# A change to a kernel

A Trainium2 kernel in Tile. Each change is traced through the code before it is run; then its result is given, and at the end why.

## The inputs

From the reference program:

~~~python
D_MODEL = 2048
BATCH = 1
SEQ = 128
DEPTH = 2
DEC_BATCH = 1
DEC_SEQ = 256
PAST_LEN = 128
GRID_W = 64
HEAD_DIM = 128
N_Q_HEADS = 8
N_KV_HEADS = 2
Q_PER_KV = N_Q_HEADS // N_KV_HEADS
ATT_WIDTH = N_Q_HEADS * HEAD_DIM
KV_WIDTH = N_KV_HEADS * HEAD_DIM
CONV_WIDTH = D_MODEL - ATT_WIDTH
CONF_WIDTH = 31
SHORT_WIDTH = 3
WINDOW = 128
Q_BLOCK = 128
ROPE_THETA = 10000.0
EPS = 1e-6
NEG_INF = -1e30
IN0 = 3 * CONV_WIDTH + 2 * ATT_WIDTH + 2 * KV_WIDTH
IN1 = 4 * CONV_WIDTH + 2 * ATT_WIDTH + 2 * KV_WIDTH
kernel_name = "hybrid_dit_prefix_context_step"
_drawn_inputs = setup_inputs
def setup_inputs(seed: int = 0) -> dict:
    key = jax.random.key(seed)
    ks = iter(jax.random.split(key, 40))
    f32 = jnp.float32
    def nrm(shape, scale):
        return jax.random.normal(next(ks), shape, f32) * scale
    def gain(n):
        return 1.0 + nrm((n,), 0.02)
    d = D_MODEL
    kv_shape = (DEC_BATCH, PAST_LEN, N_KV_HEADS, HEAD_DIM)
    return {
        "x_prompt": nrm((BATCH, SEQ, d), 1.0),
        "x_sample": nrm((DEC_BATCH, DEC_SEQ, d), 1.0),
        "cache_k0": nrm(kv_shape, 1.0),
        "cache_v0": nrm(kv_shape, 1.0),
        "cache_k1": nrm(kv_shape, 1.0),
        "cache_v1": nrm(kv_shape, 1.0),
        "c": nrm((DEC_BATCH, d), 1.0),
        "c_ctx": nrm((d,), 1.0),
        "mod_w0": nrm((d, 3 * d), 0.5 * d ** -0.5),
        "mod_b0": nrm((3 * d,), 0.01),
        "norm_g0": gain(d),
        "w_in0": nrm((d, IN0), d ** -0.5),
        "conv_w0": nrm((CONF_WIDTH, CONV_WIDTH), CONF_WIDTH ** -0.5),
        "conv_b0": nrm((CONV_WIDTH,), 0.01),
        "ln_g0": gain(CONV_WIDTH),
        "ln_b0": nrm((CONV_WIDTH,), 0.01),
        "q_norm_g0": gain(HEAD_DIM),
        "k_norm_g0": gain(HEAD_DIM),
        "w_out0": nrm((d, d), d ** -0.5),
        "mod_w1": nrm((d, 3 * d), 0.5 * d ** -0.5),
        "mod_b1": nrm((3 * d,), 0.01),
        "norm_g1": gain(d),
        "w_in1": nrm((d, IN1), d ** -0.5),
        "sink1": nrm((N_Q_HEADS,), 0.5),
        "short_w1": nrm((SHORT_WIDTH, CONV_WIDTH), SHORT_WIDTH ** -0.5),
        "w_out1": nrm((d, d), d ** -0.5),
        "final_norm_g": gain(d),
    }
def setup_inputs(seed=0):
    import zlib
    import numpy as np
    out = dict(_drawn_inputs(seed))
    spreads = {}
    factors = {'cache_k0': 8.0,
     'cache_v0': 8.0,
     'cache_k1': 8.0,
     'cache_v1': 6.589,
     'mod_b0': 4.294,
     'norm_g0': 2.989,
     'conv_b0': 8.0,
     'ln_g0': 8.0,
     'ln_b0': 26.677,
     'q_norm_g0': 8.0,
     'k_norm_g0': 2.889,
     'mod_b1': 4.314,
     'norm_g1': 2.85,
     'sink1': 64.0,
     'final_norm_g': 8.547}
    for name, (base, spread) in spreads.items():
        noise = np.random.default_rng([zlib.crc32(name.encode()), seed]).standard_normal(out[name].shape)
        drawn = base * np.exp(spread * noise) if base else spread * noise
        out[name] = __import__('jax').numpy.asarray(drawn.astype(out[name].dtype))
    for name, factor in factors.items():
        out[name] = (out[name] * factor).astype(out[name].dtype)
    return out
~~~

## The kernel

This version passes the check below. Parts that the changes do not touch are left out, as marked.

~~~python
from contextlib import ExitStack, contextmanager
import numpy as np
import concourse.bass as bass
import concourse.bacc as bacc
import concourse.tile as tile
from concourse import mybir
from concourse._compat import with_exitstack
from concourse.bass_utils import run_bass_kernel_spmd
F32 = mybir.dt.float32
F32R = mybir.dt.float32r
AF = mybir.ActivationFunctionType
ALU = mybir.AluOpType
# ... lines 13 to 16 left out
P = 128
D = 2048
KC = D // P
T = 384
TS = T + 2
NT = 3
SEQ = 128
DEC = 256
HD = 128
NH = 8
NKV = 2
CW = 1024
CONF = 31
HALF = CONF // 2
PADW = HALF + SEQ + HALF + DEC + HALF
CVW = PADW - 2 * HALF
# ... lines 33 to 39 stand in the diff
def trunk(ctx: ExitStack, tc: tile.TileContext, d: dict, o: dict):
# ... lines 41 to 47 stand in the diff
    ps_aux = ctx.enter_context(tc.tile_pool(name="ps_aux", bufs=2, space=PSUM))
    ps_gv = ctx.enter_context(tc.tile_pool(name="ps_gv", bufs=1, space=PSUM))
    def aux(name):
        return ps_aux.tile([P, 512], F32, tag="aux", name=name)
    def acc(name):
        return ps_acc.tile([P, 512], F32, tag="acc", name=name)
    ident = const.tile([P, P], F32, name="ident")
    nc.sync.dma_start(ident, d["ident"])
    def rows(tile_, at, start, name):
        src = d[name]
        if len(src.shape) == 2:
            src = src[0]
        n = src.shape[0] // P
        start(tile_[at:at + n, :], src.rearrange("(k p) -> k p", p=P))
        return at + n
    row0 = tmp.tile([96, P], F32, tag="wk", name="row0", bufs=4)
# ... lines 64 to 67 left out
    ones = const.tile([P, P], F32, name="ones")
    nc.vector.memset(ones, 1.0)
    mhalf = const.tile([P, 16], F32, name="mhalf")
    nc.vector.memset(mhalf, -0.5)
    cst = const.tile([P, KC, 32], F32, name="cst")
# ... lines 73 to 90 left out
    def side_load(dst, src):
        ins = nc.gpsimd.dma_start(dst, src).ins
        if order["hold"] is not None:
            tc.add_manual_dep(ins, order["hold"].name, SYNC, reason="side loads wait")
    def vcol(name, i):
        return vecs[name][:, i:i + 1]
    order = {"last": None, "split": None, "hold": None}
    def sync_load(dst, src):
        ins = nc.sync.dma_start(dst, src).ins
        if order["last"] is not None:
            tc.add_manual_dep(ins, order["last"].name, NOSYNC, reason="load order")
        order["last"] = ins
    def load_w(w, k0, nk, f0, nf, raw=None):
        if raw is None:
            raw = wp.tile([P, nk, nf], F32, tag="raw", name="raw")
        sync_load(raw, w[k0 * P:(k0 + nk) * P, f0:f0 + nf].rearrange("(k p) f -> p k f", p=P))
        return raw
    base = tc.cur_priority
    mods = {}
    ring = {"slots": [], "n": 0}
    def ring_slot():
        if not ring["slots"]:
            return None
        ring["n"] += 1
        return ring["slots"][ring["n"] % len(ring["slots"])]
    def gemv_block(w, f0, nf, stat, done):
        nk = 2048 // nf
        st = {}
        def unit(u):
            if u == 0:
                st["ps"] = ps_gv.tile([P, 512], F32, tag="gv", name="gv")
# ... lines 122 to 133 stand in the diff
                nc.scalar.copy(gs[:, :nf], ps[:, :nf])
                done(gs, ps)
        return [lambda u=u: unit(u) for u in range(KC // nk)]
    def mod_tile(layer, part):
        m = const.tile([P, KC, 2], F32, name=f"mod{layer}{part}")
        mods[layer, part] = m
        return m
    def mod_finish(layer, part, sl, parts):
        n = sl.stop - sl.start
        b = vecs[f"mod_b{layer}"][:, 16 * part:16 * part + 16]
        gn = vecs[f"norm_g{layer}"]
        dst = mods[layer, part][:, sl, :]
        if parts is not None:
            nc.vector.tensor_reduce(dst, parts, AX.X, ALU.add)
        bb = b[:, sl].unsqueeze(2).broadcast_to([P, n, 2])
        nc.vector.tensor_tensor(dst, dst, bb, ALU.add)
        if part == 1:
            gg = gn[:, sl].unsqueeze(2).broadcast_to([P, n, 2])
            nc.vector.scalar_tensor_tensor(dst, dst, 1.0, gg, ALU.add, ALU.mult)
    def mod_part(layer, part, widths=(512, 512, 512, 512), f0=0):
        if (layer, part) not in mods:
            mod_tile(layer, part)
        def consume(f0, nf, gs, pc):
            n = nf // P
            for i in range(n):
                nc.tensor.transpose(pc[:, i * P:(i + 1) * P], gs[:, i * P:(i + 1) * P], ident)
            sl = slice(f0 // P, (f0 + nf) // P)
            mod_finish(layer, part, sl, pc[:, :nf].rearrange("p (k g r) -> p k r g", g=4, r=32)[:, :, 0:2, :])
        units = []
        for nf in widths:
            units += gemv_block(d[f"mod_w{layer}"], part * D + f0, nf, cst,
# ... lines 165 to 182 stand in the diff
                    for g in range(2):
                        if k == 0:
                            nc.vector.tensor_scalar(av[:, g], raw[:, i], cst[:, k, g:g + 1], None, ALU.mult)
# ... lines 186 to 191 stand in the diff
                for i in range(4):
                    nc.tensor.transpose(pc[:, i * P:(i + 1) * P], av[:, g, i * P:(i + 1) * P], ident)
# ... lines 194 to 199 stand in the diff
    def bcast_cols(rs, name):
        pb = aux(name)
        for t in range(NT):
            dg = tmp.tile([P, P], F32, tag="diag", name="diag")
            nc.vector.tensor_scalar(dg, ident, rs[:, t:t + 1], None, ALU.mult)
            nc.tensor.matmul(pb[:, t * P:(t + 1) * P], lhsT=ones, rhs=dg, start=True, stop=True)
        rb = tmp.tile([P, T], F32, tag="rb", name="rb", bufs=1)
        nc.scalar.copy(rb, pb[:, :T])
        return rb
    def col_sums(av, name):
        pc = aux(name)
        for t in range(NT):
            nc.tensor.matmul(pc[:, t:t + 1], lhsT=av[:, t * P:(t + 1) * P], rhs=ones[:, :1], start=True, stop=True)
        ss = small.tile([P, NT], F32, tag="ss3", name="ss3")
        nc.vector.tensor_copy(ss, pc[:, :NT])
        return ss
    xT = big.tile([P, KC, T], F32, tag="bigA", name="xT")
    xss = const.tile([P, NT, 8], F32, name="xss")
    def x_piece(i, k0, n):
        xp = big.tile([P, NT, n * P], F32, tag="att", name="xp", bufs=3)
        sync_load(xp[:, 0, :], d["x_prompt"][0, :, k0 * P:(k0 + n) * P])
        sync_load(xp[:, 1:, :], d["x_sample"][0, :, k0 * P:(k0 + n) * P].rearrange("(t p) f -> p t f", p=P))
        for k in range(n):
            px = aux("xt_ps")
            for t in range(NT):
                nc.tensor.transpose(px[:, t * P:(t + 1) * P], xp[:, t, k * P:(k + 1) * P], ident)
            nc.vector.tensor_copy(xT[:, k0 + k, :], px[:, :T])
        for t in range(NT):
            nc.scalar.activation(xp[:, t, :], xp[:, t, :], AF.Square, accum_out=xss[:, t, i:i + 1])
    hhi = big.tile([P, KC, TS], F32R, name="hhi")
    hlo = big.tile([P, KC, TS], F32R, name="hlo")
# ... lines 231 to 247 stand in the diff
    bg = {"rate": 0.0, "due": 0.0}
    def pump():
        bg["due"] += bg["rate"]
        while bg["due"] >= 1.0 - 1e-6 and gemv_q:
            bg["due"] -= 1.0
            gemv_q.pop(0)()
    @contextmanager
# ... lines 255 to 262 left out
    def later(n):
        p = tc.cur_priority
        tc.cur_priority = p + n
        try:
            yield
        finally:
            tc.cur_priority = p + 1
# ... lines 270 to 284 stand in the diff
                    tt = slice(t * P, (t + 1) * P)
                    for n, (x, y) in enumerate(((hhi, hi), (hhi, lo), (hlo, hi))):
                        nc.tensor.matmul(pp[t], lhsT=x[:, k, tt], rhs=y[:, i, :],
                                         start=(k == k_first and n == 0), stop=(k == k_last and n == 2))
    def proj_tok(w, f0, evac, between=None, units=(0, 1, 2, 3), before=None):
        pp = [acc(f"pt{t}") for t in range(NT)]
        for u in units:
            if before:
                before(u)
            tok_unit(pp, w, u, f0, 4 * units[0], 4 * units[-1] + 3)
            if between:
                between()
            else:
                pump()
        for t in range(NT):
            evac(t, pp[t])
# ... lines 301 to 309 stand in the diff
                        fj = slice(j * P, (j + 1) * P)
                        for m, (x, y) in enumerate(((hi, hhi), (hi, hlo), (lo, hhi))):
                            nc.tensor.matmul(pp[j][:, :n], lhsT=x[:, i, fj], rhs=y[:, k, :n],
                                             start=(k == 8 * units[0] and m == 0),
                                             stop=(k == 8 * units[-1] + 7 and m == 2))
                for _ in range(FILL):
                    if fill_q:
                        fill_q.pop(0)()
# ... lines 318 to 338 stand in the diff
                rv = rope[:, 1, t, :].rearrange("p (a b c) -> p a b c", a=2, b=2)
                gv = gqk[:, i, :].rearrange("p (a b c) -> p a b c", a=2, b=2)
                ov = grope[:, i, 1, t, :].rearrange("p (a b c) -> p a b c", a=2, b=2)
                for b in range(2):
                    nc.vector.tensor_tensor(ov[:, :, b, :], rv[:, :, b, :], gv[:, :, 1 - b, :], ALU.mult)
    def rope_apply(dst, src, nh, cos, sin, w):
        cb = cos.unsqueeze(1).broadcast_to([P, nh, HD])
        sv = src.rearrange("p h (a b c) -> p h a b c", a=2, b=2)
        wv = w.rearrange("p h (a b c) -> p h a b c", a=2, b=2)
        nv = sin.rearrange("p (a b c) -> p a b c", a=2, b=2)
        for b in range(2):
            nc.vector.tensor_tensor(wv[:, :, :, b, :], sv[:, :, :, 1 - b, :],
                                    nv[:, :, b, :].unsqueeze(1).broadcast_to([P, nh, 2, 32]), ALU.mult)
        nc.vector.tensor_tensor(dst, src, cb, ALU.mult)
        nc.vector.tensor_tensor(dst, dst, w, ALU.add)
# ... lines 354 to 360 stand in the diff
        for h in range(NKV):
            nc.tensor.transpose(pk[:, h * P:(h + 1) * P], kc[:, h * HD:(h + 1) * HD], ident)
        nc.scalar.copy(kT[:, :, P:2 * P], pk[:, :2 * P].rearrange("p (h c) -> p h c", h=2))
        return kT, v
    def nat_tiles():
        return [big.tile([P, NH + NKV, HD], F32, tag="att", name=f"nat{t}", bufs=3) for t in range(NT)]
    KCOL = (0, 2 * P, 3 * P)
    VSLOT = (0, 2, 3)
    def qkv_tile(layer, t, kT, v, nat, mix, base):
# ... lines 370 to 376 stand in the diff
            nc.vector.tensor_reduce(ss, sq, AX.X, ALU.add)
            rs = small.tile([P, NH + NKV], F32, tag="rs", name="rs")
            rstd_from(rs, ss, NH + NKV, HD)
            nc.vector.tensor_tensor(x, x, rs.unsqueeze(2).broadcast_to([P, NH + NKV, HD]), ALU.mult)
            for i, h0, h1 in ((1, NH, NH + NKV), (0, 0, NH)):
                xx = x[:, h0:h1, :]
                if t == 0:
                    nc.vector.tensor_tensor(xx, xx, gqk[:, i, :].unsqueeze(1).broadcast_to([P, h1 - h0, HD]), ALU.mult)
                else:
                    rope_apply(xx, xx, h1 - h0, grope[:, i, 0, t - 1, :], grope[:, i, 1, t - 1, :], rw[:, h0:h1, :])
        elif t > 0:
            rope_apply(x, x, NH + NKV, rope[:, 0, t - 1, :], rope[:, 1, t - 1, :], rw)
        if t == 0:
            side_load(o[f"new_k{layer}"].rearrange("b s h d -> (b s) h d"), x[:, NH:, :])
            side_load(o[f"new_v{layer}"].rearrange("b s h d -> (b s) (h d)"), v[:, 0, :])
        pk = aux("kT_ps")
        for h in range(NKV):
            nc.tensor.transpose(pk[:, h * P:(h + 1) * P], x[:, NH + h, :], ident)
        nc.scalar.copy(kT[:, :, KCOL[t]:KCOL[t] + P], pk[:, :2 * P].rearrange("p (h c) -> p h c", h=2))
        for q in range(2):
            pq = aux("qT_ps")
            for i in range(4):
                nc.tensor.transpose(pq[:, i * P:(i + 1) * P], x[:, 4 * q + i, :], ident)
            nc.scalar.activation(mix[:, base + 4 * q:base + 4 * q + 4, t * P:(t + 1) * P],
                                 pq.rearrange("p (h c) -> p h c", h=4), AF.Copy, scale=float(HD) ** -0.5)
    def attend(layer, t, kv, kT, v, mix, base):
        nk = 1 if t == 0 else 3
        c0 = 0 if t == 0 else P
        slots = (0,) if t == 0 else (1, 2, 3)
        h0 = base + 4 * kv
        nm = small.tile([P, 4], F32, tag="nm", name="nm")
        den = small.tile([P, 4], F32, tag="den", name="den")
        pr = big.tile([P, 4, 3 * P], F32, tag="att", name="pr", bufs=3)
        for h in range(4):
            ps = aux("s_ps")[:, :nk * P]
            nc.tensor.matmul(ps, lhsT=mix[:, h0 + h, t * P:(t + 1) * P], rhs=kT[:, kv, c0:c0 + nk * P],
# ... lines 413 to 419 stand in the diff
            nc.scalar.activation(pr[:, h, :nk * P], ps, AF.Exp, bias=nm[:, h:h + 1], accum_out=den[:, h:h + 1])
        if layer == 1:
            se = small.tile([P, 4], F32, tag="se", name="se")
            nc.vector.tensor_tensor(se, nm, sink[:, 4 * kv:4 * kv + 4], ALU.add)
            nc.scalar.activation(se, se, AF.Exp)
            nc.vector.tensor_tensor(den, den, se, ALU.add)
        nc.vector.reciprocal(den, den)
        for h in range(4):
            nc.scalar.activation(pr[:, h, :nk * P], pr[:, h, :nk * P], AF.Copy, scale=den[:, h:h + 1])
        pT = big.tile([P, 3, 512], F32, tag="att", name="pT", bufs=3)
        for j in range(nk):
# ... lines 431 to 435 left out
        for j in range(nk):
            nc.tensor.matmul(po, lhsT=v[:, slots[j], kv * HD:(kv + 1) * HD], rhs=pT[:, j, :],
                             start=(j == 0), stop=(j == nk - 1))
        nc.scalar.copy(mix[:, h0:h0 + 4, t * P:(t + 1) * P], po.rearrange("p (h c) -> p h c", h=4))
    def qkv_evacs(v, nat, rs=None):
        def put(dst, ps, t):
            if rs is None:
                nc.scalar.copy(dst, ps)
            else:
                nc.scalar.activation(dst, ps, AF.Copy, scale=rs[:, t:t + 1])
# ... lines 446 to 456 left out
        for g, c0, c1 in GROUPS:
            nc.scalar.activation(out[:, c0:c1], ps[:, c0:c1], func, bias=b[:, g:g + 1])
    def gate_mul(mix, base, bias=False):
        def ev(c):
            def go(j, ps):
# ... lines 462 to 467 left out
                nc.vector.tensor_tensor(m, m, sg, ALU.mult)
            return go
        return ev
    def out_proj(layer, w, mix, units, each=None):
        gate = mods[layer, 2]
        for u in units:
            for k in range(8 * u, 8 * u + 8):
                split(hhi[:, k, :T], hlo[:, k, :T], mix[:, k, :])
        for fb in range(8):
            def ev(j, ps, fb=fb):
                f = 2 * fb + j
                for g, c0, c1 in GROUPS:
                    nc.vector.scalar_tensor_tensor(xT[:, f, c0:c1], ps[:, c0:c1], gate[:, f, g:g + 1], xT[:, f, c0:c1],
                                                   ALU.mult, ALU.add)
                if each:
                    each(f)
            proj_feat(w, 256 * fb, ev, units)
    def square_sum():
        av = tmp.tile([P, T], F32, tag="sacc", name="sacc", bufs=1)
        def each(f):
            if f == 0:
                nc.scalar.activation(av, xT[:, f, :], AF.Square)
            else:
                s = tmp.tile([P, T], F32, tag="wk", bufs=4, name="sqf")
                nc.scalar.activation(s, xT[:, f, :], AF.Square)
                nc.gpsimd.tensor_tensor(av, av, s, ALU.add)
        return av, each
    w0 = d["w_in0"]
# ... lines 496 to 512 stand in the diff
    k0 = 0
    for j, nf in enumerate(widths):
        n = nf // P
        with first():
            x_piece(j, k0, n)
            for _ in range(2048 // (2048 // nf * P)):
# ... lines 519 to 525 stand in the diff
            order["hold"] = order["split"]
    load_vectors()
    load_tables()
    ss0 = small.tile([P, NT], F32, tag="ss3", name="ss0")
    nc.vector.tensor_reduce(ss0, xss[:, :, :len(widths)], AX.X, ALU.add)
    rs0 = const.tile([P, NT], F32, name="rs0")
    rstd_from(rs0, ss0, NT, D)
    rb0 = bcast_cols(rs0, "rb0")
    kT, v = qkv_state(0)
    nat = nat_tiles()
    eq0, eq1, ekv = qkv_evacs(v, nat, rs0)
    for t in range(NT):
        eq0(t, pq[0][t])
        eq1(t, pq[1][t])
    cw = const.tile([P, 8, 34], F32, name="cw")
    for h in range(4):
        crow = tmp.tile([34, 256], F32, tag="cv", name="crow", bufs=2)
        side_load(crow[:31, :], d["conv_w0"][:, 256 * h:256 * h + 256])
        side_load(crow[31:34, :], d["short_w1"][:, 256 * h:256 * h + 256])
# ... lines 545 to 548 left out
    order["hold"] = None
    shift_q = mod_part(0, 0)
    lead = [6, 5, 5, 0]
    def some_shifts():
        with first():
            for _ in range(lead.pop(0)):
                shift_q.pop(0)()
# ... lines 556 to 565 stand in the diff
        for g, ts in ((0, (0,)), (1, (1, 2))):
            nc.tensor.matmul(pb, lhsT=selb[:, g, :], rhs=gs, start=True, stop=True)
            for t in ts:
                if b < 2:
                    x = nat[t][:, 4 * b:4 * b + 4, :]
                    nc.vector.tensor_tensor(x, x, pb.rearrange("p (h c) -> p h c", h=4), ALU.add)
                else:
                    x = nat[t][:, NH:, :]
                    nc.vector.tensor_tensor(x, x, pb[:, :256].rearrange("p (h c) -> p h c", h=2), ALU.add)
                    x = v[:, VSLOT[t], :]
                    nc.vector.tensor_tensor(x, x, pb[:, 256:], ALU.add)
    bias_q = [f for b in range(3) for f in gemv_block(w0, 3072 + 512 * b, 512, sst, lambda gs, ps, b=b: add_bias(b, gs, ps))]
    apad = big.tile([P, 8, PADW], F32, tag="apad", name="apad")
    nc.gpsimd.memset(apad, 0.0)
    def attention0():
        for t in range(NT):
            qkv_tile(0, t, kT, v, nat, mix, 8)
        for t in range(NT):
            for kv in range(NKV):
                attend(0, t, kv, kT, v, mix, 8)
    def conv_steps(c):
        st = {}
        def tap(j):
            if j == 0:
                st["o"] = tmp.tile([P, CVW], F32, tag="cv", name="cv", bufs=2)
                nc.vector.tensor_scalar(st["o"], apad[:, c, 0:CVW], cw[:, c, 0:1], vcol("conv_b0", c), ALU.mult, ALU.add)
            else:
                nc.vector.scalar_tensor_tensor(st["o"], apad[:, c, j:j + CVW], cw[:, c, j:j + 1], st["o"], ALU.mult, ALU.add)
        def done():
            nc.scalar.copy(apad[:, c, 0:SEQ], st["o"][:, 0:SEQ])
# ... lines 596 to 602 stand in the diff
            sg = tmp.tile([P, T], F32, tag="wk", bufs=4, name="sgb")
            biased(sg, ps, AF.Sigmoid, shift_bias(ps))
            sgs.append(sg)
        def ev_ga(j, ps, sgs=sgs, fb=fb):
            c = 2 * fb + j
            b = shift_bias(ps)
            for g, c0, c1 in GROUPS:
                p0 = HALF if g == 0 else HALF + S0
                nc.vector.scalar_tensor_tensor(apad[:, c, p0:p0 + c1 - c0], ps[:, c0:c1], b[:, g:g + 1], sgs[j][:, c0:c1],
                                               ALU.add, ALU.mult)
            with later(LATER):
                for f in conv_steps(c):
                    f()
        proj_feat(w0, 1024 + 256 * fb, ev_gb, n=TS)
# ... lines 617 to 624 stand in the diff
        for c in range(2, 8):
            nc.gpsimd.tensor_tensor(av, av, apad[:, c, :T], ALU.add)
        pm = aux("mean")
        nc.tensor.matmul(pm[:, :T], lhsT=ones, rhs=av, start=True, stop=True)
        ln["m"] = tmp.tile([P, T], F32, tag="rb", name="mean", bufs=1)
        nc.scalar.activation(ln["m"], pm[:, :T], AF.Copy, scale=1.0 / CW)
    def ln_center(c):
        nc.vector.tensor_tensor(apad[:, c, :T], apad[:, c, :T], ln["m"], ALU.subtract)
        if c == 0:
            ln["v"] = tmp.tile([P, T], F32, tag="sacc", name="lvar", bufs=1)
            nc.scalar.activation(ln["v"], apad[:, c, :T], AF.Square)
        else:
            s = tmp.tile([P, T], F32, tag="wk", bufs=4, name="sql")
            nc.scalar.activation(s, apad[:, c, :T], AF.Square)
            nc.gpsimd.tensor_tensor(ln["v"], ln["v"], s, ALU.add)
    def ln_rstd():
        ss = col_sums(ln["v"], "lnv")
        rs = small.tile([P, NT], F32, tag="rs3", name="rsl")
        rstd_from(rs, ss, NT, CW)
        ln["r"] = bcast_cols(rs, "rbl")
# ... lines 645 to 650 stand in the diff
    ln_rstd()
    for c in range(8):
        ln_out(c)
    for fb in range(4):
        def ev_a(j, ps, fb=fb):
            biased(mix[:, 2 * fb + j, :], ps, AF.Silu, shift_bias(ps))
        proj_feat(w0, 2048 + 256 * fb, ev_a, n=TS)
    evb = gate_mul(mix, 8, bias=True)
    for fb in range(4):
# ... lines 660 to 670 stand in the diff
    drain(gemv_q)
    for k in range(8):
        make_h(1, k)
    split(hhi[:, :, T:], hlo[:, :, T:], mods[1, 0])
    ss1 = col_sums(av, "ss1")
    rs1 = small.tile([P, NT], F32, tag="rs3", name="rs1")
    rstd_from(rs1, ss1, NT, D)
    rb1 = bcast_cols(rs1, "rb1")
    mix = big.tile([P, KC, T], F32, tag="bigB", name="mix1")
    w1 = d["w_in1"]
    kT, v = qkv_state(1)
    epad = big.tile([P, 8, PADW], F32, tag="apad", name="epad")
    nc.gpsimd.memset(epad, 0.0)
    def short_conv(c):
        e = epad[:, c, :]
        b = HALF - 1
        cv = tmp.tile([P, CVW], F32, tag="cv", name="cv1", bufs=2)
        nc.vector.tensor_scalar(cv, e[:, b:b + CVW], cw[:, c, 31:32], None, ALU.mult)
        nc.vector.scalar_tensor_tensor(cv, e[:, b + 1:b + 1 + CVW], cw[:, c, 32:33], cv, ALU.mult, ALU.add)
        for g, c0, c1 in GROUPS:
            f0 = 0 if g == 0 else S0
            nc.vector.scalar_tensor_tensor(mix[:, 8 + c, c0:c1], e[:, b + 2 + f0:b + 2 + f0 + c1 - c0], cw[:, c, 33:34],
                                           cv[:, f0:f0 + c1 - c0], ALU.mult, ALU.add)
    def scale_x(dst, k):
        for g, c0, c1 in GROUPS:
            ins = nc.vector.scalar_tensor_tensor(dst[:, c0:c1], xT[:, k, c0:c1], mods[1, 1][:, k, g:g + 1], rb1[:, c0:c1],
                                                 ALU.mult, ALU.mult).ins
            tc.add_manual_dep(ins, order["split"].name, NOSYNC, reason="weights first")
    def shift_split(src, k):
        for g, c0, c1 in GROUPS:
# ... lines 701 to 704 left out
    def conv_pair(fb, free):
        dcs = []
        def ev_dc(j, ps):
            s = tmp.tile([P, T], F32, tag="wk", bufs=4, name="dcs")
            if free:
                b = shift_bias(ps)
                nc.vector.tensor_tensor(s, ps[:, :T], rb1, ALU.mult)
# ... lines 712 to 715 left out
        def ev_dx(j, ps):
            c = 2 * fb + j
            if free:
                b = shift_bias(ps)
                x = tmp.tile([P, T], F32, tag="wk", bufs=4, name="dxs")
                nc.vector.tensor_tensor(x, ps[:, :T], rb1, ALU.mult)
            for g, c0, c1 in GROUPS:
                p0 = HALF if g == 0 else HALF + S0
                e = epad[:, c, p0:p0 + c1 - c0]
                if free:
                    nc.vector.scalar_tensor_tensor(e, x[:, c0:c1], b[:, g:g + 1], dcs[j][:, c0:c1], ALU.add, ALU.mult)
                else:
                    nc.vector.tensor_tensor(e, ps[:, c0:c1], dcs[j][:, c0:c1], ALU.mult)
            short_conv(c)
        kw = dict(units=(1, 0), n=TS) if free else {}
        proj_feat(w1, 3584 + 256 * fb, ev_dc, **kw)
        proj_feat(w1, 4608 + 256 * fb, ev_dx, **kw)
    spare = [big.tile([P, 2, T], F32, tag="att", name="spare", bufs=3) for _ in range(2)]
    order1 = (*range(8, KC), *range(8))
    scaled = {k: spare[k // 2 - 4][:, k % 2, :] if 8 <= k < 12 else mix[:, k, :] for k in order1}
# ... lines 736 to 741 stand in the diff
    proj_tok(w1, 0, eq0, units=late,
             before=lambda u: [shift_split(scaled[k], k) for k in range(4 * u, 4 * u + 4)])
    proj_tok(w1, 512, eq1, units=late)
    proj_tok(w1, 1024, ekv, units=late)
    for t in range(NT):
        qkv_tile(1, t, kT, v, nat, mix, 0)
    for t in range(NT):
        for kv in range(NKV):
# ... lines 750 to 756 stand in the diff
            nc.vector.tensor_tensor(m, ps[:, :T], m, ALU.mult)
        return go
    for fb in range(4):
        proj_feat(w1, 2560 + 256 * fb, ev_db(2 * fb))
# ... lines 761 to 766 stand in the diff
    y = []
    gf = const.tile([P, KC], F32, name="gf")
    frow = tmp.tile([KC, P], F32, tag="diag", name="frow")
    side_load(frow, d["final_norm_g"].rearrange("(k p) -> k p", p=P))
    pg = aux("gfT")
    nc.tensor.transpose(pg[:, :KC], frow, ident[:KC, :KC])
    nc.vector.tensor_copy(gf, pg[:, :KC])
    av, square = square_sum()
    tail = []
    def y_block(q, t, new=aux):
        py = new("y_ps")
        for i in range(4):
            nc.tensor.transpose(py[:, i * P:(i + 1) * P], xT[:, 4 * q + i, t * P:(t + 1) * P], ident)
        return py
    def each(f):
        if not y:
            y.append(big.tile([P, NT, D], F32, tag="bigB", name="y"))
        if f < KC - 2:
            square(f)
        else:
            tail.append(tmp.tile([P, T], F32, tag="wk", bufs=4, name="sqf"))
            nc.scalar.activation(tail[-1], xT[:, f, :], AF.Square)
        nc.vector.tensor_scalar(xT[:, f, :], xT[:, f, :], gf[:, f:f + 1], None, ALU.mult)
# ... lines 790 to 796 stand in the diff
    for n, x in enumerate(tail):
        for t in range(NT):
            nc.tensor.matmul(pc[:, t:t + 1], lhsT=x[:, t * P:(t + 1) * P], rhs=ones[:, :1], start=(n == 0 and t == 0),
                             stop=(n == 2 and t == NT - 1))
    rs2 = small.tile([P, NT], F32, tag="rs3", name="rs2")
    nc.vector.tensor_scalar(rs2, pc[:, :NT], 1.0 / D, EPS, ALU.mult, ALU.add)
    nc.gpsimd.tensor_tensor(rs2, rs2, mhalf[:, :NT], ALU.pow)
    y = y[0]
    def finish(t, c0, c1, src, act):
        dst = o["y_prompt"][0] if t == 0 else o["y_sample"][0, (t - 1) * P:t * P, :]
        if act:
            nc.scalar.activation(y[:, t, c0:c1], src, AF.Copy, scale=rs2[:, t:t + 1])
        else:
            nc.vector.tensor_scalar(y[:, t, c0:c1], src, rs2[:, t:t + 1], None, ALU.mult)
        nc.sync.dma_start(dst[:, c0:c1], y[:, t, c0:c1])
    finish(0, 0, 512, y[:, 0, 0:512], False)
    finish(0, 512, 1536, y[:, 0, 512:1536], False)
    finish(0, 1536, D, y_block(3, 0), True)
    for t in range(1, NT):
# ... lines 816 to 818 left out
_INS = ["x_prompt", "x_sample", "cache_k0", "cache_v0", "cache_k1", "cache_v1", "c", "c_ctx",
        "mod_w0", "mod_b0", "norm_g0", "w_in0", "conv_w0", "conv_b0", "ln_g0", "ln_b0",
        "q_norm_g0", "k_norm_g0", "w_out0", "mod_w1", "mod_b1", "norm_g1", "w_in1", "sink1",
        "short_w1", "w_out1", "final_norm_g"]
_OUTS = [("y_prompt", (1, SEQ, D)), ("y_sample", (1, DEC, D)),
         ("new_k0", (1, SEQ, NKV, HD)), ("new_v0", (1, SEQ, NKV, HD)),
         ("new_k1", (1, SEQ, NKV, HD)), ("new_v1", (1, SEQ, NKV, HD))]
def _tables():
# ... lines 827 to 837 left out
    tri = np.stack([np.where(j <= i, 0.0, -1e30), np.where(j >= i, 0.0, -1e30)], axis=1).astype(f)
# ... lines 839 to 842 left out
    selb = np.repeat(sel[:, :, None], P, axis=2)
# ... lines 844 to 853 left out
    for name, shape in _OUTS:
# ... lines 855 to 859 left out
~~~

## The check

Each version is built for the chip and then run in the instruction-level simulator with its race detector on. The run must end, and the outputs must be finite and agree with the reference within bounds. A version can fail by a data race, a semaphore race, a deadlock, NaN or inf, wrong values, a read of memory that it has not written, or a refusal by the build. The simulator fills memory that was never written with NaN and refuses most reads of bytes that still belong to an earlier tile. Tile gives a tile its slot at its first write; tiles of one tag take their slots in the order in which the code first writes them, while other ready work may be reordered; a deadlock over slots is found when the kernel is built.

## Change 1, to the kernel above

~~~diff
--- before.py
+++ after.py
@@ -33,7 +33,12 @@
 S0 = SEQ + HALF
 EPS = 1e-6
 LATER = 4000
+NRAW = 6
+NHI = 3
+NLO = 3
 FILL = 3
+RA = 1.5
+RB = 1.1
 GRID_W = 64
 GROUPS = ((0, 0, SEQ), (1, SEQ, T))
 @with_exitstack
@@ -41,7 +46,7 @@
     nc = tc.nc
     const = ctx.enter_context(tc.tile_pool(name="const", bufs=1))
     big = ctx.enter_context(tc.tile_pool(name="big", bufs=1))
-    wp = ctx.enter_context(tc.tile_pool(name="wp", bufs=3))
+    wp = ctx.enter_context(tc.tile_pool(name="wp", bufs=NRAW))
     tmp = ctx.enter_context(tc.tile_pool(name="tmp", bufs=2))
     small = ctx.enter_context(tc.tile_pool(name="small", bufs=2))
     ps_acc = ctx.enter_context(tc.tile_pool(name="ps_acc", bufs=5, space=PSUM))
@@ -122,12 +127,14 @@
             ps = st["ps"]
             slot = ring_slot()
             if slot is not None:
-                slot = slot.rearrange("p (k f) -> p k f", f=nf)
-            raw = load_w(w, nk * u, nk, f0, nf, slot)
+                raws = [load_w(w, nk * u, nk, f0, nf, slot.rearrange("p (k f) -> p k f", f=nf))]
+            else:
+                raws = [load_w(w, nk * u + nk // 2 * i, nk // 2, f0, nf) for i in range(2)]
             for i in range(nk):
                 g = i % 4
                 k = nk * u + i
-                nc.tensor.matmul(ps[32 * g:32 * g + 32, :nf], lhsT=stat[:, k, :], rhs=raw[:, i, :],
+                raw = raws[i * len(raws) // nk]
+                nc.tensor.matmul(ps[32 * g:32 * g + 32, :nf], lhsT=stat[:, k, :], rhs=raw[:, i % raw.shape[1], :],
                                  start=(k < 4), stop=(k >= KC - 4))
             if nk * (u + 1) == KC:
                 gs = tmp.tile([P, 512], F32, tag="gs", name="gs", bufs=1)
@@ -165,18 +172,15 @@
                                 lambda gs, ps, f0=f0, nf=nf: consume(f0, nf, gs, ps))
             f0 += nf
         return units
-    def mod_vector(layer, part, blocks):
+    def mod_vector(layer, part, j, av, ring):
         if (layer, part) not in mods:
             mod_tile(layer, part)
         w = d[f"mod_w{layer}"]
-        gt = big.tile([P, 8 * PADW], F32, tag="apad", name="gt")
-        av = gt[:, :1024].rearrange("p (g f) -> p g f", g=2)
-        for j in blocks:
-            f0 = part * D + 512 * j
+        f0 = part * D + 512 * j
+        av = av.rearrange("p (g f) -> p g f", g=2)
+        with later(LATER):
             for u in range(8):
-              with later(LATER):
-                o0 = 1024 * (1 + (8 * j + u) % 2)
-                raw = gt[:, o0:o0 + 1024].rearrange("p (k f) -> p k f", k=2)
+                raw = ring[u % len(ring)].rearrange("p (k f) -> p k f", k=2)
                 side_load(raw, w[2 * u * P:(2 * u + 2) * P, f0:f0 + 512].rearrange("(k p) f -> p k f", p=P))
                 for i in range(2):
                     k = 2 * u + i
@@ -186,6 +190,7 @@
                         else:
                             nc.vector.scalar_tensor_tensor(av[:, g], raw[:, i], cst[:, k, g:g + 1], av[:, g],
                                                            ALU.mult, ALU.add)
+        def done():
             sl = slice(4 * j, 4 * j + 4)
             for g in range(2):
                 pc = ps_gv.tile([P, 512], F32, tag="gv", name="gvt")
@@ -194,6 +199,7 @@
                 nc.vector.tensor_reduce(mods[layer, part][:, sl, g:g + 1], pc.rearrange("p (k c) -> p k c", k=4),
                                         AX.X, ALU.add)
             mod_finish(layer, part, sl, None)
+        return done
     def rstd_from(dst, src, n, mean):
         nc.gpsimd.tensor_scalar(dst, src, 1.0 / mean, EPS, ALU.mult, ALU.add)
         nc.gpsimd.tensor_tensor(dst, dst, mhalf[:, :n], ALU.pow)
@@ -231,17 +237,17 @@
     def split(dst_hi, dst_lo, src):
         nc.scalar.copy(dst_hi, src)
         order["split"] = nc.vector.tensor_tensor(dst_lo, src, dst_hi.bitcast(F32), ALU.subtract).ins
-    def make_h(layer, k, rb=None, shift=False):
-        a, s = mods[layer, 1], mods[layer, 0] if shift else None
+    def make_h(layer, k):
+        for g, c0, c1 in GROUPS:
+            a = mods[layer, 1][:, k, g:g + 1]
+            nc.scalar.activation(hhi[:, k, c0:c1], xT[:, k, c0:c1], AF.Copy, scale=a)
+            nc.vector.scalar_tensor_tensor(hlo[:, k, c0:c1], xT[:, k, c0:c1], a, hhi[:, k, c0:c1].bitcast(F32),
+                                           ALU.mult, ALU.subtract)
+    def make_normed(k, rb):
         h = tmp.tile([P, T], F32, tag="wk", bufs=4, name="h32")
         for g, c0, c1 in GROUPS:
-            if rb is None:
-                nc.vector.tensor_scalar(h[:, c0:c1], xT[:, k, c0:c1], a[:, k, g:g + 1], None, ALU.mult)
-            else:
-                nc.vector.scalar_tensor_tensor(h[:, c0:c1], xT[:, k, c0:c1], a[:, k, g:g + 1], rb[:, c0:c1],
-                                               ALU.mult, ALU.mult)
-            if shift:
-                nc.vector.tensor_scalar(h[:, c0:c1], h[:, c0:c1], s[:, k, g:g + 1], None, ALU.add)
+            nc.vector.scalar_tensor_tensor(h[:, c0:c1], xT[:, k, c0:c1], mods[0, 1][:, k, g:g + 1], rb[:, c0:c1],
+                                           ALU.mult, ALU.mult)
         split(hhi[:, k, :T], hlo[:, k, :T], h)
     gemv_q = []
     fill_q = []
@@ -270,15 +276,15 @@
     def drain(lst):
         while lst:
             lst.pop(0)()
-    def wsplit(raw_half, nk, nf):
-        hi = wp.tile([P, nk, nf], F32R, tag="whi", name="whi", bufs=2)
-        lo = wp.tile([P, nk, nf], F32R, tag="wlo", name="wlo", bufs=2)
-        split(hi, lo, raw_half)
+    def load_split(w, k0, nk, f0, nf):
+        raw = load_w(w, k0, nk, f0, nf)
+        hi = wp.tile([P, nk, nf], F32R, tag="whi", name="whi", bufs=NHI)
+        lo = wp.tile([P, nk, nf], F32R, tag="wlo", name="wlo", bufs=NLO)
+        split(hi, lo, raw)
         return hi, lo
     def tok_unit(pp, w, u, f0, k_first=0, k_last=KC - 1):
-        raw = load_w(w, 4 * u, 4, f0, 512)
         for hf in range(2):
-            hi, lo = wsplit(raw[:, 2 * hf:2 * hf + 2, :], 2, 512)
+            hi, lo = load_split(w, 4 * u + 2 * hf, 2, f0, 512)
             for i in range(2):
                 k = 4 * u + 2 * hf + i
                 for t in range(NT):
@@ -301,9 +307,8 @@
     def proj_feat(w, f0, evac, units=(0, 1), n=T):
         pp = [acc(f"pf{j}") for j in range(2)]
         for u in units:
-            raw = load_w(w, 8 * u, 8, f0, 256)
             for hf in range(2):
-                hi, lo = wsplit(raw[:, 4 * hf:4 * hf + 4, :], 4, 256)
+                hi, lo = load_split(w, 8 * u + 4 * hf, 4, f0, 256)
                 for i in range(4):
                     k = 8 * u + 4 * hf + i
                     for j in range(2):
@@ -318,21 +323,20 @@
             pump()
         for j in range(2):
             evac(j, pp[j])
-    selb = const.tile([P, 2, P], F32, name="selb")
     rope = const.tile([P, 2, 2, HD], F32, name="rope")
-    tri = const.tile([P, 2, P], F32, name="tri")
-    gqk = const.tile([P, 2, HD], F32, name="gqk")
     nsink = const.tile([P, NH], F32, name="nsink")
     sink = const.tile([P, NH], F32, name="sink")
-    grope = const.tile([P, 2, 2, 2, HD], F32, name="grope")
+    tables = {}
     def load_tables():
-        side_load(selb, d["selb"])
         side_load(rope, d["rope"])
-        side_load(tri, d["tri"])
+        side_load(sink, d["sink1"].rearrange("(a f) -> a f", a=1).broadcast_to([P, NH]))
+        nc.vector.tensor_scalar(nsink, sink, -1.0, None, ALU.mult)
+    def gain_tables(room):
+        grope = room[:, 2048:3072].rearrange("p (i s t c) -> p i s t c", i=2, s=2, t=2)
+        gqk = room[:, 1792:2048].rearrange("p (i c) -> p i c", i=2)
+        tables["q"] = (gqk, grope)
         for i, nm in enumerate(("q_norm_g0", "k_norm_g0")):
             side_load(gqk[:, i, :], d[nm].rearrange("(a f) -> a f", a=1).broadcast_to([P, HD]))
-        side_load(sink, d["sink1"].rearrange("(a f) -> a f", a=1).broadcast_to([P, NH]))
-        nc.vector.tensor_scalar(nsink, sink, -1.0, None, ALU.mult)
         for i in range(2):
             for t in range(2):
                 nc.vector.tensor_tensor(grope[:, i, 0, t, :], rope[:, 0, t, :], gqk[:, i, :], ALU.mult)
@@ -354,7 +358,7 @@
     def qkv_state(layer):
         kT = big.tile([P, NKV, 512], F32, tag="kT", name="kT")
         v = big.tile([P, 4, NKV * HD], F32, tag="v", name="v")
-        kc = tmp.tile([P, NKV * HD], F32, tag="kc", name="kc", bufs=1)
+        kc = tmp.tile([P, NKV * HD], F32, tag="cv", name="kc", bufs=2)
         side_load(kc, d[f"cache_k{layer}"].rearrange("b s h d -> (b s) (h d)"))
         side_load(v[:, 1, :], d[f"cache_v{layer}"].rearrange("b s h d -> (b s) (h d)"))
         pk = aux("kcT")
@@ -370,7 +374,9 @@
         x = nat[t]
         scratch = mix[:, 8 - base:16 - base, :].rearrange("p c t -> p (c t)")
         sq = scratch[:, 0:1280].rearrange("p (h c) -> p h c", c=HD)
-        rw = scratch[:, 1792:3072].rearrange("p (h c) -> p h c", c=HD)
+        w0 = 1792 if layer else 0
+        rw = scratch[:, w0:w0 + 1280].rearrange("p (h c) -> p h c", c=HD)
+        gqk, grope = tables["q"]
         if layer == 0:
             nc.scalar.activation(sq, x, AF.Square)
             ss = small.tile([P, NH + NKV], F32, tag="ss", name="ss")
@@ -413,7 +419,7 @@
                              start=True, stop=True)
             if layer == 1 and t > 0:
                 sl = slice(2 * P, 3 * P) if t == 1 else slice(P, 2 * P)
-                nc.vector.tensor_tensor(ps[:, sl], ps[:, sl], tri[:, t - 1, :], ALU.add)
+                nc.vector.tensor_tensor(ps[:, sl], ps[:, sl], tables["tri"][:, t - 1, :], ALU.add)
             nc.vector.tensor_reduce(nm[:, h:h + 1], ps, AX.X, ALU.max, negate=True)
             if layer == 1:
                 nc.vector.tensor_tensor(nm[:, h:h + 1], nm[:, h:h + 1], nsink[:, 4 * kv + h:4 * kv + h + 1], ALU.min)
@@ -496,17 +502,14 @@
     ring_a = big.tile([P, 3, 2048], F32, tag="bigB", name="ring")
     ring_b = big.tile([P, 8 * PADW], F32, tag="apad", name="ring2")
     ring["slots"] = [ring_a[:, 0], ring_a[:, 1], ring_a[:, 2], ring_b[:, :2048]]
-    def q_unit(k0):
-        raw = load_w(w0, k0, 2, 3072, 1024)
-        for i in range(2):
-            k = k0 + i
-            hi, lo = wsplit(raw[:, i:i + 1, :], 1, 1024)
-            for b in range(2):
-                for t in range(NT):
-                    tt = slice(t * P, (t + 1) * P)
-                    for n, (x, y) in enumerate(((hhi, hi), (hhi, lo), (hlo, hi))):
-                        nc.tensor.matmul(pq[b][t], lhsT=x[:, k, tt], rhs=y[:, 0, 512 * b:512 * b + 512],
-                                         start=(k == 0 and n == 0), stop=(k == KC - 1 and n == 2))
+    def q_unit(k):
+        hi, lo = load_split(w0, k, 1, 3072, 1024)
+        for b in range(2):
+            for t in range(NT):
+                tt = slice(t * P, (t + 1) * P)
+                for n, (x, y) in enumerate(((hhi, hi), (hhi, lo), (hlo, hi))):
+                    nc.tensor.matmul(pq[b][t], lhsT=x[:, k, tt], rhs=y[:, 0, 512 * b:512 * b + 512],
+                                     start=(k == 0 and n == 0), stop=(k == KC - 1 and n == 2))
     widths = (256, 256, 512, 512, 512)
     scale_q = mod_part(0, 1, widths)
     pq = [[acc("q0") for t in range(NT)], [acc("q1"), acc("q1"), aux("q1")]]
@@ -519,7 +522,7 @@
                 scale_q.pop(0)()
             for k in range(k0, k0 + n):
                 make_h(0, k)
-        for k in range(k0, k0 + n, 2):
+        for k in range(k0, k0 + n):
             q_unit(k)
         k0 += n
         if j == 1:
@@ -556,10 +559,14 @@
     proj_tok(w0, 4096, ekv, between=some_shifts)
     ring["slots"] = []
     for k in range(KC):
-        make_h(0, k, rb0)
+        make_normed(k, rb0)
     mix = big.tile([P, KC, T], F32, tag="bigB", name="mix0")
     split(hhi[:, :, T:], hlo[:, :, T:], mods[0, 0])
-    sst = mix[:, 3:5, :].rearrange("p c t -> p (c t)")[:, 128:640].rearrange("p (k c) -> p k c", c=32)
+    spare = mix[:, :8, :].rearrange("p c t -> p (c t)")
+    gain_tables(spare)
+    selb = spare[:, :256].rearrange("p (g c) -> p g c", g=2)
+    side_load(selb, d["selb"])
+    sst = spare[:, 1280:1792].rearrange("p (k c) -> p k c", c=32)
     nc.gpsimd.memset(sst, 0.0)
     nc.gpsimd.tensor_copy(sst[:, :, 0:2], mods[0, 0])
     def add_bias(b, gs, pb):
@@ -596,7 +603,7 @@
             nc.scalar.copy(apad[:, c, SEQ:T], st["o"][:, S0:S0 + DEC])
         return [lambda j=j: tap(j) for j in range(CONF)] + [done]
     bg["rate"] = 2.0
-    gemv_q.extend(bias_q + mod_part(0, 2) + mod_part(1, 1) + mod_part(1, 0, (512, 512, 512)))
+    gemv_q.extend(bias_q + mod_part(0, 2) + mod_part(1, 1) + mod_part(1, 0, (512,)))
     for fb in range(4):
         sgs = []
         def ev_gb(j, ps, sgs=sgs):
@@ -617,8 +624,13 @@
         proj_feat(w0, 256 * fb, ev_ga, n=TS)
         if fb == 1:
             attention0()
-            bg["rate"] = 1.1
+            bg["rate"] = RA
+    def area(tag, n):
+        return big.tile([P, {"apad": 8 * PADW, "att": 1280}.get(tag, 1024)], F32, tag=tag, name="area", bufs=n)
     ln = {}
+    vring = [area("att", 3)[:, :1024] for _ in range(2)]
+    sums = [area(tag, n) for tag, n in (("kT", 1), ("v", 1), ("att", 3))]
+    shifts = [mod_vector(1, 0, j, sums[j - 1][:, :1024], vring) for j in (1, 2, 3)]
     def ln_mean():
         av = tmp.tile([P, T], F32, tag="sacc", name="lsum", bufs=1)
         nc.gpsimd.tensor_tensor(av, apad[:, 0, :T], apad[:, 1, :T], ALU.add)
@@ -645,6 +657,7 @@
     def ln_out(c):
         nc.vector.tensor_tensor(apad[:, c, :T], apad[:, c, :T], ln["r"], ALU.mult)
         nc.scalar.activation(apad[:, c, :T], apad[:, c, :T], AF.Silu, scale=vcol("ln_g0", c), bias=vcol("ln_b0", c))
+    bg["rate"] = RB
     ln_mean()
     for c in range(8):
         ln_center(c)
@@ -660,11 +673,12 @@
         proj_feat(w0, 4608 + 256 * fb, evb(2 * fb), n=TS)
     for c in range(8):
         nc.vector.tensor_tensor(mix[:, c, :], mix[:, c, :], apad[:, c, :T], ALU.mult)
-    mod_vector(1, 0, (3,))
     out_proj(0, d["w_out0"], mix, (1,))
     av, square = square_sum()
     def each(f):
         square(f)
+        if f in (3, 5, 7) and shifts:
+            shifts.pop(0)()
         if f >= 8:
             make_h(1, f)
     out_proj(0, d["w_out0"], mix, (0,), each)
@@ -736,6 +750,9 @@
     conv_pair(0, True)
     fill_q.extend((lambda k=k: scale_x(scaled[k], k)) for k in order1)
     conv_pair(1, True)
+    tri = mix[:, 8:16, :].rearrange("p c t -> p (c t)")[:, 1536:1792].rearrange("p (t c) -> p t c", t=2)
+    side_load(tri, d["tri"])
+    tables["tri"] = tri
     nat = nat_tiles()
     eq0, eq1, ekv = qkv_evacs(v, nat)
     late = (2, 3, 0, 1)
@@ -750,7 +767,9 @@
             attend(1, t, kv, kT, v, mix, 0)
     for fb in range(2, 4):
         conv_pair(fb, False)
-    mod_vector(1, 2, (0, 1, 2, 3))
+    vring = [area(tag, n)[:, :1024] for tag, n in (("att", 3), ("apad", 1))]
+    sums = [area(tag, n) for tag, n in (("kT", 1), ("v", 1), ("att", 3), ("att", 3))]
+    gates = [mod_vector(1, 2, j, sums[j][:, :1024], vring) for j in range(4)]
     def ev_db(c):
         def go(j, ps):
             m = mix[:, 8 + c + j, :]
@@ -761,6 +780,8 @@
     evd = gate_mul(mix, 8)
     for fb in range(4):
         proj_feat(w1, 5632 + 256 * fb, evd(2 * fb))
+    for done in gates:
+        done()
     evc = gate_mul(mix, 0)
     for fb in range(4):
         proj_feat(w1, 1536 + 256 * fb, evc(2 * fb))
@@ -790,7 +811,7 @@
         if f % 4 == 1 and f > 4:
             q = f // 4 - 1
             nc.scalar.copy(y[0][:, 0, 512 * q:512 * q + 512], y_block(q, 0))
-    out_proj(1, d["w_out1"], mix, (0, 1), each)
+    out_proj(1, d["w_out1"], mix, (1, 0), each)
     mid = [y_block(q, 1, acc) for q in range(3)]
     pc = aux("ss2")
     tail.insert(0, av)
~~~

### Trace

1. Hunks in order.
- Constants NRAW=6, NHI=NLO=3, RA, RB; pool `wp` goes to 6 bufs.
- `gemv_block`: two half-size `raw` tiles when there is no ring slot.
- `mod_vector`: one block j per call, sums and ring passed in, a returned `done`.
- `make_h`: writes `hhi`/`hlo` directly; `make_normed` is new.
- `load_split` replaces `wsplit` in `tok_unit`, `proj_feat` and `q_unit`.
- Const tiles `selb`, `tri`, `gqk`, `grope` removed; `gain_tables(room)` added.
- `kc` moves to tag cv; `rw` moves to offset 0 in layer 0.
- `attend` reads `tables["tri"]`.
- Layer 0: `selb`, `sst`, gain tables inside `mix[:, :8]`.
- `area` tiles on tags att, kT, v, apad; `mod_part(1, 0, (512,))`.
- `done` calls at f 3, 5, 7 and before `evc`.
- Layer 1: `tri` inside `mix[:, 8:16]`, loaded after `conv_pair(1, True)`.
- `out_proj(1, ...)` takes units (1, 0).

2. Space. `raw` was 3 x 8 KiB and is now 6 x 4 KiB: 24 KiB both times. `whi` and `wlo` grow from 2 x 4 to 3 x 4 KiB each, +8192 bytes. Removed: selb 1024, tri 1024, gqk 1024, grope 4096, kc 1024, together 8192. The net is zero. `area` asks 1280 floats on att (x_piece already takes 3*512=1536), 1024 on kT and v (both 1024), 8*429 on apad. No tag grows.

3. `gemv_block` indices. With nf=512, nk=4: `raws[i * 2 // 4]` gives 0,0,1,1 and `i % 2` gives 0,1,0,1. The second load starts at row block nk*u+2, so i=2 meets k=4u+2. With a ring slot, len 1 gives raws[0] and i % nk = i. Every k meets its rows.

4. `make_h`. ScalarE writes the rounded `hhi` with a [P,1] scale, and VectorE forms x*a minus `hhi.bitcast(F32)`. All operands are in SBUF, in the same start quadrant. The `make_h(1, f)` calls with f >= 8 write `hhi` rows 8 to 15 while `out_proj(0, ..., (0,), each)` reads rows 0 to 7. No clash. `order["split"]` is still set by `q_unit` through `split` before `order["hold"] = order["split"]`.

5. Layer 0 tables in `mix`. The flat ranges in `mix[:, :8]` (3072 floats) are selb 0:256, sst 1280:1792, gqk 1792:2048, grope 2048:3072; scratch `sq` and `rw` are both 0:1280. Could `sq` overwrite `selb` before the biases read it? Bias units number 12; fb=0 and fb=1 run four `proj_feat` calls of two units, so 8 pumps at rate 2.0 pop 16 entries before `attention0()`. All `add_bias` reads come earlier in the code. `sq` is reduced into `ss` before `rw` is written, and Tile tracks that reuse. `sst` is also last read by those units. The gain tables stay intact until `ev_a` writes `mix[:, 0:8]` after attention0. Layer 0 holds.

6. `mod_vector` areas. att has three slots: two in `vring`, one in `sums[2]`, first written in that order. `shifts` covers j=1,2,3 with `sums[0..2]`; `mod_part(1, 0, (512,))` covers block 0, and `drain(gemv_q)` plus the pops at f=3,5,7 come before `split(hhi[:, :, T:], ..., mods[1, 0])`. The later kT/v/att tiles wait on reads whose transposes come before them in the code. For the gates: att, apad in the ring, kT, v, att, att as sums, again three att slots. The four `done` calls come before `out_proj(1, ...)`, which reads `mods[1, 2]`. No cycle shows.

7. `out_proj` with units (1, 0): start falls on k=8, m=0 and stop on k=7, m=2. These are the first and last matmuls issued. The splits run for both units first.

8. Layer 1 `tri`. The line is `tri = mix[:, 8:16, :].rearrange("p c t -> p (c t)")[:, 1536:1792]`. With T=384, 1536/384 = 4, so the bytes are `mix[:, 12, 0:256]`. `rw` in layer 1 is 1792:3072, disjoint from it. Short conv results for c=0..3 sit in mix rows 8 to 11, also disjoint. Who else owns row 12 at that time?

9. `scaled = {k: spare[k // 2 - 4][:, k % 2, :] if 8 <= k < 12 else mix[:, k, :] for k in order1}`. For k=12 the value is `mix[:, 12, :]`: the scaled normalized input. Its writer is `scale_x(scaled[k], k)`, queued in `fill_q` before `conv_pair(1, True)`. In that call two `proj_feat` run 2 units x 2 halves with FILL=3 pops, 24 pops for 16 entries. First trip: k=8,9,10. Second: k=11,12,13. Last needed trip: the sixteenth entry, k=7. All rows are therefore written by the end of `conv_pair(1, True)`.

10. Who reads row 12 next? `proj_tok(w1, 0, eq0, units=late, before=lambda u: [shift_split(scaled[k], k) ...])`. u=2 takes k=8..11 from `spare`; u=3 takes k=12..15 from `mix`. Code order is thus `scale_x` into row 12, `side_load(tri, d["tri"])` over columns 0:256 of row 12, then `shift_split(scaled[12], 12)`. Could Tile let the read pass the DMA? No: it tracks write-after-write and read-after-write on the tile, so the DMA lands after `scale_x` and before the read. The body of `shift_split` is partly left out, but its `src` argument is this view and it supplies `hhi`/`hlo` for the projections. Nothing printed rewrites row 12 in between.

11. Values. The table is 0.0 or -1e30: `np.where(j <= i, 0.0, -1e30)`, stacked on axis 1. Feature block 12 of token columns 0 to 255 is thus replaced. Token column 1 has -1e30 on partition 0, and higher columns on more. `shift_split` keeps these finite. `proj_tok` multiplies by w_in1 of scale 2048^-0.5, about 0.022, so q, k and v reach roughly 1e28 to 1e29, still finite in fp32. Layer 1 has no q/k normalisation: `elif t > 0: rope_apply`, and t=0 gets nothing. The transposes and the 128^-0.5 scale keep them finite.

12. `attend(1, 0, ...)` then multiplies q by k: about 1e28 * 1e28 = 1e56, above the fp32 limit near 3.4e38. Scores become infinite; `nm` takes their negated maximum, and `AF.Exp` on an infinite score with bias of the opposite infinity is NaN. `conv_pair(2, False)` would later multiply two such values as well.

13. Weighing. Steps 2 to 7 closed. The overwrite of `mix[:, 12, 0:256]` by `tri` is ordered, so it is no race, and the bytes are written, so no stale-read refusal applies. It happens on every schedule, and its magnitude overflows in the layer 1 scores before any output comparison. The forecast is a failure by inf or NaN; finite wrong values are the less likely label.

Verdict before the run: it produces NaN or inf (chance of passing: 4 in 100).

### Result

The version produced NaN or inf.

~~~text
NonfiniteError: s_ps_7337 has 2976 nan elements, 18.1640625%
~~~

## Trying a fix

Steps 8 to 12 found it: `tri` replaces `scaled[12]` before `shift_split` reads it, so the layer 1 scores overflow. The message's `s_ps` is that score tile; 2976 NaN of 16384 elements is 18.1640625%, one 128 x 128 tile, the shape at t=0.

~~~diff
--- before.py
+++ after.py
@@ -752,5 +752,4 @@
     conv_pair(1, True)
     tri = mix[:, 8:16, :].rearrange("p c t -> p (c t)")[:, 1536:1792].rearrange("p (t c) -> p t c", t=2)
-    side_load(tri, d["tri"])
     tables["tri"] = tri
     nat = nat_tiles()
@@ -761,4 +760,5 @@
     proj_tok(w1, 512, eq1, units=late)
     proj_tok(w1, 1024, ekv, units=late)
+    side_load(tri, d["tri"])
     for t in range(NT):
         qkv_tile(1, t, kT, v, nat, mix, 0)
~~~

The load now follows every `shift_split`, so row 12 is consumed before the mask replaces it. `rw` starts at float 1792, and `short_conv(4)` writes row 12 only after all `attend` calls. No space is added. The DMA waits on earlier work only, so no cycle appears. The remaining risk is a second fault in the layer 1 gates or final projection, which the failed run may not have reached. Chance of passing: 88 in 100.

The patched version passed the check.

The simulator run confirms that moving the load behind the three `proj_tok` calls cures the fault; the patched version was not run on a chip. Every move of the change stays, `tri` in `mix` included. The load gives up only a place earlier in code order, since it has to wait for `shift_split(scaled[12], 12)` in any case. The forecast's worry about the layer 1 gates and final projection did not come true.

## Why change 1 failed

The rule that decides the case is that a live row is not to be reused before its last read. It comes from the code: Tile keeps code order on these bytes, so a write placed too early is an ordered overwrite and not a race. Before the change `tri` had its own const tile, which kept the mask away from the activations. A chip would compute from the same overwritten activations.

The trace in hindsight. The forecast was right, and steps 8 to 10 decided it by finding row 12 live between `scale_x` and `shift_split`.

Step 12 places the NaN too late: "`AF.Exp` on an infinite score with bias of the opposite infinity is NaN". The message finds it in `s_ps` already, so it arises no later than the score matmul, where infinities of both signs can meet in one dot product.

Step 11 says "higher columns on more". That holds up to column 127; the second half, `j >= i`, has fewer as the column grows. It takes i as the partition, whose definition is left out. Its "roughly 1e28 to 1e29" is low at the top: with 127 rows of -1e30 the typical size is about 2.5e29, and single values can be larger.

Step 10 rested on the partly omitted body of `shift_split`; the message fits that reading. The patched version, with step 2's pools, step 6's areas and step 7's reversed units unchanged, settles those doubts for the simulator.

To carry over. When a constant table moves from its own tile into a slice of a working buffer, list every alias of that slice, here through the `scaled` dictionary, and place the load after the last read of the data living there.
